# A change to a kernel

A Trainium2 kernel in raw Bass. Each change is traced through the code before it is run; then its result is given, and at the end why.

## The inputs

From the reference program:

~~~python
D_MODEL = 1024
BATCH = 1
SEQ = 1024
DEPTH = 2
DEC_BATCH = 8
DEC_SEQ = 1
PAST_LEN = 1024
PAGE_SIZE = 128
N_A = DEPTH // 2
N_B = DEPTH - N_A
M_HEADS = 4
M_DK = 128
M_DV = 256
M_CHUNK = 64
M_IN = 2 * M_HEADS * M_DK + 2 * M_HEADS * M_DV + 2 * M_HEADS
D_FF = 2816
CONV_W = 3
MLA_HEADS = 16
Q_LORA = 384
KV_LORA = 256
QK_NOPE = 64
QK_ROPE = 32
V_HEAD = 64
ROPE_THETA = 10000.0
Q_BLOCK = 128
ATT_SCALE = (QK_NOPE + QK_ROPE) ** -0.5
EPS = 1e-6
kernel_name = 'yoco_mlstm_mla_convffn_adaln_step'
~~~

The reference program's inputs, by name, type and shape:

~~~text
x_prompt: float32 [1, 1024, 1024]
x_sample: float32 [8, 1, 1024]
state_mlstm_C: float32 [1, 8, 4, 128, 256]
state_mlstm_n: float32 [1, 8, 4, 128]
state_mlstm_m: float32 [1, 8, 4]
state_conv: float32 [2, 8, 2, 2816]
cache_ckv: float32 [80, 128, 256]
cache_kpe: float32 [80, 128, 32]
page_table: int32 [8, 8]
c_prompt: float32 [1, 1024]
c_sample: float32 [8, 1024]
g_norm1: float32 [2, 1024]
g_norm2: float32 [2, 1024]
w_ada: float32 [2, 1024, 6144]
b_ada: float32 [2, 6144]
w_up: float32 [2, 1024, 5632]
w_conv: float32 [2, 3, 2816]
b_conv: float32 [2, 2816]
w_down: float32 [2, 2816, 1024]
w_m_in: float32 [1, 1024, 3080]
b_m_gates: float32 [1, 8]
g_m_head: float32 [1, 4, 256]
w_m_out: float32 [1, 1024, 1024]
g_kv_in: float32 [1024]
w_ada_kv: float32 [1024, 2048]
b_ada_kv: float32 [2048]
w_dkv: float32 [1024, 288]
g_kv: float32 [256]
w_uk: float32 [256, 16, 64]
w_uv: float32 [256, 16, 64]
w_dq: float32 [1, 1024, 384]
g_q: float32 [1, 384]
w_uq: float32 [1, 384, 1536]
w_o: float32 [1, 1024, 1024]
g_final: float32 [1024]
~~~

## The kernel

This version passes the check below. Parts that the changes do not touch are left out, as marked.

~~~python
from contextlib import ExitStack, contextmanager
import concourse.bass as bass
from concourse import mybir
F32 = mybir.dt.float32
F32R = mybir.dt.float32r
I32 = mybir.dt.int32
ALU = mybir.AluOpType
ACT = mybir.ActivationFunctionType
AX = mybir.AxisListType
P = 128
D = 1024
KT = D // P
SEQ = 1024
NS = 8
NT = SEQ + NS
CH = NT // 3
NC9 = NS + 1
HEADS = 4
DV = 256
NCK = SEQ // P
NF = 2816 // P
EPS = 1e-6
MH = 16
KVL = 256
ATT_SCALE = float(64 + 32) ** -0.5
SH1, SC1, GT1, SH2, SC2, GT2 = 0, 8, 16, 24, 32, 40
MODL = 48
SHKV, SCKV = 96, 104
NMOD = 112
G_HEAD, GPH = 4, 3
# ... lines 31 to 37 stand in the diff
U_PAIR = U_DQ + 3
UPP = 6
U_FF1 = U_PAIR + 4 * UPP
T_N0 = 0
# ... lines 42 to 48 stand in the diff
T_N2 = T_FF0 + FF_FILLS
T_DKV = T_N2 + 1
T_DQ = T_DKV + 3
# ... lines 52 to 54 left out
GS = 4
# ... lines 56 to 104 left out
class Steps:
    def __init__(self, eng, sem):
        self.eng, self.sem, self.base, self.k, self.i, self.per = eng, sem, 0, 0, None, 0
    def done(self, ins):
        ins.then_inc(self.sem, 1)
        self.k += 1
    def sync(self):
        at = self.base + self.k
        self.eng.wait_ge(self.sem, at if self.i is None else self.i * self.per + at)
    def link(self, ins):
        self.done(ins)
        self.sync()
# ... lines 117 to 119 left out
        self.k, self.per = 0, per
# ... lines 121 to 129 left out
def program(nc, t, ctx):
# ... lines 131 to 134 left out
    def slot(T):
        s = 3 * (T % 2)
        return ps[:, s:s + 3, 0:CH]
    def flat(T, n, off=0):
        o = 1536 * (T % 2) + off
        return psf[:, o:o + n]
    START, LIMIT = 16512, 229344
    class Region:
        def __init__(self, at):
            self.at = at
        def __call__(self, name, shape, dt=F32):
            n = 4
            for d in shape[1:]:
                n *= d
            n = (n + 31) // 32 * 32
            out = nc.alloc_sbuf_tensor_at(name, shape, dt, offset=self.at)
            self.at += n
            assert self.at <= LIMIT, (name, self.at, LIMIT)
            return out
    R = Region(START)
    x = R("x", [P, KT, NT])
    raw = [R(f"w_raw{j}", [P, KT, P]) for j in range(2)]
    hi = [R(f"w_hi{j}", [P, KT, P], F32R) for j in range(2)]
    lo = [R(f"w_lo{j}", [P, KT, P], F32R) for j in range(2)]
# ... lines 159 to 166 left out
    ident = R("ident", [P, P])
    ones = R("ones", [P, P])
    nsm = R("norm_samples", [P, KT, NS])
    eps = R("eps", [P, 1])
    tmp = R("x_samples_add", [P, KT, NS])
    ln_now = R("ln_now", [P, 1])
    BASE = R.at
    R = Region(BASE)
    hnh_m, hnl_m = R("hn_head_m", [P, KT, NT], F32R), R("hn_rest_m", [P, KT, NT], F32R)
# ... lines 176 to 186 stand in the diff
    o_bc = R.at
    bc = R("row_bcast", [P, 2, NT])
    cs = R("state_s", [P, NS, DV])
    caug = R("state_p", [P, DV + 1])
# ... lines 191 to 195 left out
    kiw, prod = R("kiw", [P, NS]), R("prod", [P, NS])
    vs = R("v_rows", [NS, DV])
    sd, sh, sq2 = R("s_den", [P, 2, NS]), R("s_h", [P, 2, NS]), R("s_sq", [P, 2, NS])
    sv, hv, hd = R("s_var", [P, 2, NS]), R("h_var", [P, 3, NCK]), R("h_den", [P, 2, NCK])
# ... lines 200 to 214 left out
    M = dict(hnh=hnh_m, hnl=hnl_m, qT=nbuf_m[:, 0:NT], kT=nbuf_m[:, NT:2 * NT],
             vT=nbuf_m[:, 2 * NT:4 * NT].rearrange("p (j n) -> p j n", j=2),
             of=nbuf_m[:, 0:2 * NT].rearrange("p (j n) -> p j n", j=2),
             so=nbuf_m[:, 2 * NT:4 * NT].rearrange("p (j n) -> p j n", j=2),
             dm=dm, p=p_, wk=wk, qw=qw, oh=oh, ol=ol, hs=hs, va=va, bc=bc, cs=cs, caug=caug, ns=ns_,
             bs=bs, cols=cols, colh=colh, cmask=cmask, kiw=kiw, prod=prod, vs=vs, sd=sd, sh=sh,
             sq2=sq2, sv=sv, hv=hv, hd=hd, gh=gh, ghl=ghl, bg=bg, m0=m0, mp=mp, g=g_, li=li, lf=lf,
             m=m_, b=b_, t3=t3, rows=rows, reset=reset, tmp=tmp,
             act_per=22, dve_per=PER["dve_m"])
    B0 = dict(hnh=hnh_m, hnl=hnl_m, acc=acc_m, rstd=rstd_m,
              sq=[nbuf_m[:, 0:1024], nbuf_m[:, 1024:2048]],
              xr=nbuf_m[:, 0:2048].rearrange("p (j n) -> p j n", j=2),
              hf=nbuf_m[:, 2048:4096].rearrange("p (j n) -> p j n", j=2))
# ... lines 228 to 237 stand in the diff
    def ffn_buffers(n):
        R = Region(BASE)
        d = {}
        d["hnh"], d["hnl"] = R(f"hn_head_f{n}", [P, KT, NT], F32R), R(f"hn_rest_f{n}", [P, KT, NT], F32R)
# ... lines 242 to 258 left out
    R = Region(BASE)
    B1 = dict(F0, sq=[R(f"norm_squares_f0{k}", [P, SEQ]) for k in range(2)], acc=R("norm_sum_f0", [P, NT]))
    R = Region(BASE)
# ... lines 262 to 285 left out
    R = Region(o_L)
    sq_l = [R(f"norm_squares_l{k}", [P, SEQ]) for k in range(2)]
    B2 = dict(BL, sq=sq_l, acc=R("norm_sum_l", [P, NT]))
    R = Region(o_L)
# ... lines 290 to 312 left out
    R = Region(Q.at)
# ... lines 314 to 356 left out
    w_split = sem("w_split")
# ... lines 358 to 361 left out
    a_free = sem("a_free")
    act_step = sem("act_step")
    dve_step = sem("dve_step")
    full = sem("full")
# ... lines 366 to 383 left out
    samp_dve = sem("samp_dve")
    c_full = sem("c_full")
    c_upd = sem("c_upd")
# ... lines 387 to 389 left out
    hho_ready = sem("hho_ready")
# ... lines 391 to 400 left out
    oh_ready = sem("oh_ready")
# ... lines 402 to 441 left out
    a0_loaded = [sem(f"a0_loaded{g}") for g in range(G_HEAD)]
    free = [sem("free0"), sem("free1")]
    kv_loaded = [[sem(f"kv_loaded{b}{s}") for s in range(GS)] for b in range(2)]
    A = Steps(nc.scalar, act_step)
    def fl(eng, T, i=0, tper=0):
        eng.wait_ge(full, T + 1 + i * tper)
    def ev(eng, T, i=0, tper=0):
        eng.wait_ge(free[T % 2], T // 2 + 1 + i * (tper // 2))
# ... lines 450 to 459 stand in the diff
        pool, s = nc.gpsimd, ring(u + per)
        pool.wait_ge(w_loaded[u % 2], (u // 2 + 1) * 16 + i * (per // 2 * 16))
        if free_fill is not None:
            fl(pool, free_fill, i, tper)
        for k in range(0, n, 2):
            ins = pool.tensor_tensor(hi[s][:, k:k + 2, :], raw[u % 2][:, k:k + 2, :],
                                     ones[:, :].unsqueeze(1).to_broadcast([P, 2, P]), ALU.mult)
        ins.then_inc(w_head, 1)
        pool.wait_ge(w_head, u + 1 + i * per)
        for k in range(0, n, 2):
            ins = pool.tensor_tensor(lo[s][:, k:k + 2, :], raw[u % 2][:, k:k + 2, :],
# ... lines 471 to 479 stand in the diff
        at = u + i * per
        nc.sync.dma_start(araw[u % 2][:, :, :], t["ada_units"][bass.ds(at, 1)]
                          .rearrange("a p k c -> p (a k) c")).then_inc(a_loaded[u % 2], 16)
    def pe_ada_units(g, parts, bank, i=0, per=0, before=None):
        pe = nc.tensor
        if 0 in parts and before is not None:
            pe.wait_ge(a_free, before + i * per)
        for a in parts:
            pe.wait_ge(a_loaded[a % 2], (2 * (g - G_HEAD) + a // 2 + 1) * 16 + i * (per * 32))
# ... lines 489 to 497 left out
    def pe_ada_start(g):
        pe = nc.tensor
        if g >= 2:
            pe.wait_ge(a_free, g - 1)
# ... lines 502 to 504 left out
    def dve_ada_rows(g, bank, i=0, per=0):
        nc.vector.wait_ge(a_used, 4 * g + 4 + i * (per * 4))
        nc.vector.tensor_copy(ada_rows[g >= G_FF - 1][:, bank - 6, :], ps[:, bank, :]).then_inc(a_rows, 1)
    def pe_ada_turn(g, bank, i=0, per=0):
        pe = nc.tensor
        pe.wait_ge(a_rows, g + 1 + i * per)
# ... lines 511 to 514 left out
    def dve_ada(g, bank, i=0, per=0):
        dve = nc.vector
        dve.wait_ge(a_turned, g + 1 + i * per)
        at = 4 * g + i * (4 * per)
        dve.tensor_tensor(mod[:, bass.ds(at, 4), :],
                          ps[:, bank, 0:4 * NC9].rearrange("p (n c) -> p n c", c=NC9),
                          b_ada[:, bass.ds(at, 4)].unsqueeze(2).to_broadcast([P, 4, NC9]),
                          ALU.add).then_inc(a_free, 1)
    def products(out, wh, wl, xh, xl, cols, first, last):
        for p_, (w, v) in enumerate(((wh, xh), (wh, xl), (wl, xh))):
# ... lines 525 to 529 left out
    def pe_up(u, i, per, T, tper, xh, xl, wait_k=None, part_used=None, between=None):
        pe, s = nc.tensor, ring(u + per)
        pe.wait_ge(w_split, u + 1 + i * per)
        take(T, i, tper)
        for kt in range(KT):
            if wait_k is not None:
                pe.wait_ge(hn_ready, wait_k + kt)
            mm = products(lambda c: slot(T)[:, c, :], hi[s][:, kt, :], lo[s][:, kt, :],
                          xh[:, kt, :], xl[:, kt, :], THIRDS, kt == 0, kt == KT - 1)
            if part_used is not None and kt < KT - 1:
                mm.then_inc(part_used, 1)
            if between is not None and kt < KT - 1:
                between(kt)
        mm.then_inc(full, 1)
    def pe_up_two(u, T, xh, xl, wait_k, samples=0):
        pe, s = nc.tensor, (ring(u), ring(u + 1))
        pe.wait_ge(w_split, u + 2)
        for g in range(2):
            take(T + g)
        for kt in range(KT):
            pe.wait_ge(hn_ready, wait_k + max(kt, samples))
            for g in range(2):
                mm = products(lambda c: slot(T + g)[:, c, :], hi[s[g]][:, kt, :], lo[s[g]][:, kt, :],
                              xh[:, kt, :], xl[:, kt, :], THIRDS, kt == 0, kt == KT - 1)
# ... lines 554 to 560 stand in the diff
                if m == 0 and tile_ready is not None:
                    tile_ready(j)
                mm = products(lambda c: slot(T + m)[:, c, :], hi[ring(u + per)][:, m, :],
                              lo[ring(u + per)][:, m, :], xh, xl, THIRDS, j == 0, j == len(us) - 1)
            mm.then_inc(full, 1)
    def dve_add_down(T, i, tper, gate, tmp):
        dve = nc.vector
        for m in range(KT):
            fl(dve, T + m, i, tper)
            g = mod[:, gate + m, 0:1]
            v = slot(T + m)
            dve.scalar_tensor_tensor(x[:, m, 0:2 * CH].rearrange("p (c n) -> p c n", n=CH),
                                     v[:, 0:2, :], g,
                                     x[:, m, 0:2 * CH].rearrange("p (c n) -> p c n", n=CH),
                                     ALU.mult, ALU.add)
            dve.scalar_tensor_tensor(x[:, m, 2 * CH:SEQ], v[:, 2, 0:SEQ - 2 * CH], g,
                                     x[:, m, 2 * CH:SEQ], ALU.mult, ALU.add).then_inc(x_done, 1)
            dve.tensor_tensor(tmp[:, m, :], v[:, 2, SEQ - 2 * CH:CH], mod[:, gate + m, 1:NC9],
                              ALU.mult).then_inc(free[(T + m) % 2], 1)
        ev(dve, T + KT - 1, i, tper)
        dve.tensor_tensor(x[:, :, SEQ:NT], x[:, :, SEQ:NT], tmp[:, :, :], ALU.add)\
           .then_inc(x_done, 1)
    def act_squares(n, x_final, B):
        act = nc.scalar
        for k in range(KT):
            x_final(k)
            used = 6 * n + (0 if k < 2 else max(1, k - 2))
            if used:
                act.wait_ge(sq_used, used)
            act.activation(B["sq"][k % 2][:, :], x[:, k, 0:SEQ], ACT.Square).then_inc(sq_ready, 1)
        if n != 3:
            act_squares_samples(x_final)
    def act_squares_samples(x_final):
        x_final(KT)
        nc.scalar.activation(nsm[:, :, :], x[:, :, SEQ:NT], ACT.Square).then_inc(sq_ready, 1)
# ... lines 596 to 629 left out
    def act_rstd(T, width, dst):
# ... lines 631 to 633 left out
        A.link(act.activation(dst, flat(T, NT), ACT.Ln, scale=1.0 / width, bias=eps[:, 0:1]))
        act.activation(dst, dst, ACT.Exp, scale=-0.5).then_inc(free[T % 2], 1)
    def dve_norm_out(n, T, gain, scale_tile, shift_tile, B, S, used=None, keep=False, between=None):
        dve = nc.vector
        hnh, hnl, xr, hf, rstd = B["hnh"], B["hnl"], B["xr"], B["hf"], B["rstd"]
# ... lines 639 to 666 left out
    def act_norm_out(n, shift_tile, B, used=None):
        act = nc.scalar
        for k in range(KT):
# ... lines 670 to 674 left out
            if k >= 2:
                act.wait_ge(hn_ready, 9 * n + k - (used is not None and k <= 4))
# ... lines 677 to 680 left out
            act.activation(B["hnh"][:, k, 0:SEQ], B["hf"][:, k % 2, :], ACT.Copy).then_inc(hf_ready, 1)
# ... lines 682 to 717 left out
    def pe_ffn(n, U, T, F, ada):
        pe = nc.tensor
        hnh, hnl, hh, hl = F["hnh"], F["hnl"], F["hh"], F["hl"]
# ... lines 721 to 749 left out
    def conv_tile(S_dve, F, f, i, T, tper, hbase):
# ... lines 751 to 771 left out
        dve.tensor_tensor(ht[:, f, :].rearrange("p (c n) -> p c n", n=CH),
                          si[:, :].rearrange("p (c n) -> p c n", n=CH), slot(T + 1),
                          ALU.mult).then_inc(free[(T + 1) % 2], 1)
# ... lines 775 to 778 left out
    def dve_ffn(S, n, layer, T, F, gate, ada):
# ... lines 780 to 804 left out
        per = 2 + 14 + 1
# ... lines 806 to 810 left out
    def act_ffn(n, layer, T, F):
        act = nc.scalar
        hbase = 22 * layer
        def tile(f, i, T2, tper, first):
# ... lines 815 to 821 left out
            act.activation(F["aext"][:, f, 2:].rearrange("p (c n) -> p c n", n=CH), slot(T2), ACT.Copy)\
               .then_inc(free[T2 % 2], 1)
# ... lines 824 to 826 left out
            if not first:
                fl(act, T + 13 - 12, i, 12)
            act.activation(F["hh"][:, f, :], F["htmp"][:, f, :], ACT.Copy).then_inc(hh_ready, 1)
        for f in range(2):
            tile(f, 0, T + 2 * f, 0, True)
        with act.Fori(1, 11) as i:
# ... lines 833 to 841 stand in the diff
        for k in range(4):
            load_unit(U_HEAD + k)
            if k:
                for a in range(2):
                    load_ada(4 * G_HEAD + 2 * (k - 1) + a)
# ... lines 847 to 852 left out
        def head_loads(h):
            rs = t["row_scratch"][bass.ds(h, 1)]
            sp.dma_start(bc[:, :, :], rs[:, 0:2, :].to_broadcast([P, 2, NT])).then_inc(head_loaded, 16)
            sp.dma_start(bs[:, :], rs[:, 2, SEQ:NT].to_broadcast([P, NS])).then_inc(head_loaded, 16)
# ... lines 857 to 860 left out
        def head_outs(h):
            sp.dma_start(t["C_prompt"][bass.ds(h, 1)].rearrange("h d v -> d (h v)"), M["caug"][:, 0:DV])\
              .then_inc(head_out, 16)
            sp.dma_start(t["n_prompt"][bass.ds(h, 1)].rearrange("h d v -> d (h v)"), M["caug"][:, DV:DV + 1])\
              .then_inc(head_out, 16)
            sp.dma_start(t["C_sample"][bass.ds(h, 1)].rearrange("h b d v -> d (h b) v"), M["cs"][:, :, :])\
# ... lines 867 to 913 stand in the diff
        S.done(dve.memset(t3[:, :], 0.0))
        fl(dve, T_GATES)
        v = slot(T_GATES)
        c3 = lambda a: a.rearrange("p (c n) -> p c n", n=CH)
        S.done(dve.tensor_scalar(c3(li[:, :]), v[0:HEADS], M["bg"][:, 0:1], None, ALU.add))
        dve.tensor_copy(c3(g[:, :]), v[64:64 + HEADS]).then_inc(free[T_GATES % 2], 1)
# ... lines 920 to 934 left out
        ck = lambda a: a.rearrange("p (c n) -> p c n", n=P)
# ... lines 936 to 946 left out
        dve.tensor_copy(M["cols"][:, :, :, :].rearrange("p h q c -> p c q h"),
                        flat(T_COLS, SEQ).rearrange("p (c q z) -> p c q z", c=NCK, z=32)[:, :, 0:3, 0:HEADS])\
           .then_inc(free[T_COLS % 2], 1)
# ... lines 950 to 965 left out
    def pe_mlstm(M):
        pe = nc.tensor
        hnh, hnl = M["hnh"], M["hnl"]
        pe_up_two(U_GATES, T_GATES, hnh, hnl, 2)
        qT, kT, vT, va, p_, wk, qw, ca, hs = (M[n] for n in ("qT", "kT", "vT", "va", "p", "wk", "qw", "caug", "hs"))
        ck = lambda a, c: a[:, c * P:(c + 1) * P]
        def cols():
            pe.wait_ge(rows_ready, 1)
            take(T_COLS)
            for c in range(NCK):
                mm = pe.transpose(flat(T_COLS, 96, c * P), M["t3"][:, c * P:(c + 1) * P], ident[0:96, 0:96])
# ... lines 977 to 1018 stand in the diff
            def sample_rows(g):
# ... lines 1020 to 1041 stand in the diff
                if kt:
                    chunk(kt - 1)
# ... lines 1044 to 1074 stand in the diff
        def head(h):
            T = head_fill(h)
            c3 = lambda a: a.rearrange("p (c n) -> p c n", n=CH)
# ... lines 1078 to 1083 stand in the diff
            evac(1, M["kT"][:, :])
            evac(2, M["vT"][:, 0, :])
# ... lines 1086 to 1099 stand in the diff
                                     scale=M["bc"][:, 1, SEQ + b:SEQ + b + 1])
                if b < NS - 1:
                    A.done(ins)
                else:
# ... lines 1104 to 1117 stand in the diff
            act.wait_ge(hvar_ready, 1 + h)
            act.activation(M["hv"][:, 2, :], M["hv"][:, 1, :], ACT.Sqrt, bias=eps[:, 0:1])\
# ... lines 1120 to 1129 stand in the diff
            head(h)
    def dve_mlstm(S, M):
        dve = nc.vector
        gate_rows(S, M)
        ev(dve, T_COLS)
        def head(h):
            T = head_fill(h)
# ... lines 1137 to 1144 stand in the diff
                if c < NCK - 1:
# ... lines 1146 to 1152 stand in the diff
            q_s, k_s = M["qT"][:, SEQ:NT], M["kT"][:, SEQ:NT]
            S.done(dve.tensor_tensor(M["kiw"][:, :], k_s, bc[:, 0, SEQ:NT], ALU.mult))
            S.link(dve.tensor_tensor(ns[:, :], ns[:, :], bc[:, 1, SEQ:NT], ALU.mult))
            S.link(dve.tensor_tensor(ns[:, :], ns[:, :], M["kiw"][:, :], ALU.add))
            S.done(dve.tensor_tensor(M["prod"][:, :], ns[:, :], q_s, ALU.mult))
# ... lines 1158 to 1174 stand in the diff
                dve.wait_ge(c_upd, c + 1 + 8 * h)
# ... lines 1176 to 1193 stand in the diff
                    else:
                        ins.then_inc(samp_dve, 1)
            S.sync()
            dve.sem_inc(samp_dve, 1)
            hs, hd, hv = M["hs"], M["hd"], M["hv"]
            S.link(dve.scalar_tensor_tensor(hd[:, 0, :], hs[:, :, DV], -1.0, hs[:, :, DV], ALU.mult, ALU.max))
# ... lines 1200 to 1205 left out
            S.link(dve.reciprocal(hd[:, 0, :], hv[:, 2, :]))
            S.link(dve.tensor_tensor(hd[:, 0, :], hd[:, 0, :], hd[:, 1, :], ALU.mult))
            dve.tensor_tensor(hs[:, :, 0:DV], hs[:, :, 0:DV],
                              hd[:, 0, :].unsqueeze(2).to_broadcast([P, NCK, DV]), ALU.mult)\
# ... lines 1210 to 1237 stand in the diff
                ev(dve, T2, h, TPH)
                S.sync()
                dve.sem_inc(of_ready, 1)
            for j in range(2):
# ... lines 1242 to 1255 stand in the diff
    AUG = [slice(96, 104), slice(32, 40)]
    ROT = [slice(64, 96), slice(0, 32)]
    HALF = [slice(0, 64), slice(64, P)]
# ... lines 1259 to 1261 left out
    def ring_take(step):
        F = AT[step]
# ... lines 1264 to 1279 left out
    def pool_split(name, after):
# ... lines 1281 to 1286 left out
        pool.tensor_tensor(h_, r_, ones[:, :].unsqueeze(1).to_broadcast([P, n, P]), ALU.mult).then_inc(w_head, 1)
        pool.wait_ge(w_head, u + 1)
        pool.tensor_tensor(l_, r_, h_.bitcast(F32), ALU.subtract).then_inc(w_split, 1)
    def split_done(eng, name):
        eng.wait_ge(w_split, U_PAIR + UNIT_AT[name] + 1)
# ... lines 1292 to 1368 left out
    def sp_mla():
# ... lines 1370 to 1372 left out
        for pos, name in enumerate(SPLIT_UNITS):
# ... lines 1374 to 1381 left out
            nc.sync.wait_ge(w_split, u - 1)
# ... lines 1383 to 1389 left out
        for r, T, sums in ((3, T_CKN, L["ck_sum"]), (4, T_QN, L["cq_sum"])):
# ... lines 1391 to 1406 left out
    def latent_split(S, T, raw_, tiles, gcol, rstd, xh, xl, first):
# ... lines 1408 to 1412 left out
        for k in range(tiles):
            dve.wait_ge(lat_head, first + k + 1)
# ... lines 1415 to 1417 left out
    def act_latent_raw(T, raw_, tiles):
        act = nc.scalar
        for k in range(tiles):
            fl(act, T + k)
            act.activation(raw_[:, k, :].rearrange("p (c n) -> p c n", n=CH), slot(T + k), ACT.Copy)\
               .then_inc(free[(T + k) % 2], 1)
# ... lines 1424 to 1429 left out
    def dve_latent(S, B, L):
        dve = nc.vector
        T = T_DKV + 2
        cos, sin, ta, tb = L["cos"], L["sin"], L["ta0"], L["tb0"]
        c3 = lambda a: a.rearrange("p (c n) -> p c n", n=CH)
# ... lines 1435 to 1652 left out
    def dve_attention(S, L, N):
# ... lines 1654 to 1667 left out
        def normalize(h):
# ... lines 1669 to 1673 left out
            for half in range(2):
                ins = dve.tensor_tensor(at[HALF[e], :, half, :],
# ... lines 1676 to 1697 left out
        def query_rests(p):
            for e in range(2):
                dve.wait_ge(q_head, 2 * p + e + 1)
                ins = dve.scalar_tensor_tensor(ql[e][HALF[e], :], ring_slot(("queries", p))[HALF[e]], ATT_SCALE,
# ... lines 1702 to 1706 left out
        def key_rests(p):
            for e in range(2):
                dve.wait_ge(k_head, 2 * p + e + 1)
                ins = dve.tensor_tensor(kl[e][HALF[e], :], ring_slot(("keys", p))[HALF[e]],
# ... lines 1711 to 1725 left out
        def evict(step):
            F = AT.get(step)
# ... lines 1728 to 1821 left out
        T = TS["q_latent",]
# ... lines 1823 to 1829 left out
        T = TS["q_turned",]
# ... lines 1831 to 1909 left out
        for p_ in range(8):
# ... lines 1911 to 1928 left out
    def turned_copy(eng, name, Z):
        T = TS[name]
        fl(eng, T)
        dst = Z["kT"][:, 0:SEQ] if name[0] == "rotated" else Z["cT"][name[2]][:, name[3], 0:SEQ]
        ins = eng.tensor_copy(dst, flat(T, SEQ)) if eng is nc.vector else eng.activation(dst, flat(T, SEQ), ACT.Copy)
# ... lines 1934 to 1955 left out
    def dve_samples(S, Z, L, N):
# ... lines 1957 to 1965 left out
        T = TS["q_latent",]
        fl(dve, T)
        dve.tensor_copy(Z["qx"][:, :], flat(T, SEQ)).then_inc(free[T % 2], 1)
        T = TS["q_turned",]
# ... lines 1970 to 1978 left out
                S.done(dve.tensor_copy(Z["kT"][QUARTER[s], SEQ:SEQ + 1], L["kps"][:, at:at + 1]))
# ... lines 1980 to 2000 left out
            dve.tensor_scalar(Z["ol"][:, :], ps[:, 6 + b, 0:KVL], Z["ri"][:, b:b + 1], None, ALU.mult)\
               .then_inc(z_ol, 1)
        def turned_out(b):
            dve.wait_ge(z_ot, b + 1)
            v = ps[:, 6 + b, Z_OT:Z_OT + KVL].rearrange("p (a s w) -> p a s w", a=2, s=GS)[:, :, :, 0:MH]
            for a in range(2):
                ins = dve.tensor_copy(Z["olT"][:, a, :, GS * b:GS * b + GS].rearrange("p h s -> p s h"), v[:, a])
# ... lines 2008 to 2031 left out
        at = Z["at"][:, 0:KT * NS].rearrange("p (k b) -> p k b", b=NS)
# ... lines 2033 to 2149 left out
        S = Steps(dve, dve_step)
# ... lines 2151 to 2189 left out
def kernel(**a):
# ... lines 2191 to 2207 left out
    units = [up(wg)]
# ... lines 2209 to 2228 left out
    for i in range(4):
        for pp in range(2):
            hs = slice(4 * i + 2 * pp, 4 * i + 2 * pp + 2)
# ... lines 2232 to 2244 left out
    ada = [groups(a["w_ada"][0]), groups(a["w_ada"][1]), groups(a["w_ada_kv"]), up(a["w_o"][0])]
# ... lines 2246 to 2292 left out
    ck = tr(r["ckv_out"], (2, 1, 0)).reshape(1032, 256)
# ... lines 2294 to 2301 left out
~~~

## The check

Each version is built for the chip and then run in the instruction-level simulator with its race detector on. The run must end, and the outputs must be finite and agree with the reference within bounds. A version can fail by a data race, a semaphore race, a deadlock, NaN or inf, wrong values, a read of memory that it has not written, or a refusal by the build. The simulator fills memory that was never written with NaN and refuses most reads of bytes that still belong to an earlier tile.

## Change 1, to the kernel above

~~~diff
--- before.py
+++ after.py
@@ -31,7 +31,10 @@
 G_FF = G_HEAD + GPH * HEADS
 U_GATES = 0
 U_HEAD, UPH = 1, 8
-U_FF0 = U_HEAD + HEADS * UPH
+U_LOOP = U_HEAD - 2
+UQ, UK, UW1, UV0, UV1, UW0, UO0, UO1 = range(UPH)
+U_LAST = U_LOOP + HEADS * UPH
+U_FF0 = U_LAST + 2
 FF_UNITS = 3 * NF
 U_DKV = U_FF0 + FF_UNITS
 U_DQ = U_DKV + 3
@@ -42,7 +45,10 @@
 T_GATES = 1
 T_HEAD, TPH = 3, 22
 T_COLS = T_HEAD + 2
-T_N1 = T_HEAD + HEADS * TPH
+K_DOWN, K_TURN, K_QK, K_O0, K_CHUNK, K_O1, K_SAMP, K_HS = 4, 12, 15, 16, 17, 18, 19, 20
+T_LOOP = T_HEAD - KT
+T_LAST = T_LOOP + HEADS * TPH
+T_N1 = T_LAST + KT
 T_FF0 = T_N1 + 1
 TPF = 12
 FF_FILLS = 4 + 10 * TPF + 8
@@ -176,11 +182,14 @@
     o_nbuf = R.at
     nbuf_m = R("norm_buf_m", [P, 4160])
     o_pair = R.at
-    dm, p_ = R("decay", [P, NCK, P]), R("p_m", [P, SEQ])
-    wk, qw = R("wk", [P, NCK, P]), R("qw", [P, SEQ])
-    R.at = o_pair
-    oh, ol = R("o_head", [P, 2, NT], F32R), R("o_rest", [P, 2, NT], F32R)
+    dm, qw = R("decay", [P, NCK, P]), R("qw", [P, SEQ])
+    o_late = R.at
+    p_, wk = R("p_m", [P, SEQ]), R("wk", [P, NCK, P])
+    R.at = o_late
+    ol = R("o_rest", [P, 2, NT], F32R)
+    R.at = o_pair + 16512
     o_hs = R.at
+    oh = Region(o_hs)("o_head", [P, 2, NT], F32R)
     hs = R("h_tokens", [P, NCK, DV + 1])
     o_va = R.at
     va = R("v_aug", [P, NCK, DV + 1])
@@ -228,10 +237,14 @@
     R = Region(LIMIT - 2 * 4 * KT * P)
     hi.append(R("w_hi2", [P, KT, P], F32R))
     lo.append(R("w_lo2", [P, KT, P], F32R))
-    R = Region(o_va)
+    R = Region(o_hs + 8256)
     hi.append(R("w_hi3", [P, KT, P], F32R))
     lo.append(R("w_lo3", [P, KT, P], F32R))
     assert R.at <= o_bc
+    R = Region(o_pair)
+    hi.append(R("w_hi4", [P, KT, P], F32R))
+    lo.append(R("w_lo4", [P, KT, P], F32R))
+    assert R.at <= o_late
     TOP = LIMIT - 2 * 4 * KT * P
     ada_rows.append(Region(TOP - 4096)("ada_rows_f", [P, 2, 512]))
     araw0 = Region(BASE)("ada_raw_start", [P, 4 * G_HEAD, KT, P])
@@ -450,10 +463,10 @@
     def take(T, i=0, tper=0):
         if not (isinstance(i, int) and T // 2 + i * (tper // 2) == 0):
             nc.tensor.wait_ge(free[T % 2], T // 2 + i * (tper // 2))
-    def load_unit(u, i=0, per=0, n=KT):
+    def load_unit(u, i=0, per=0, n=KT, at=0):
         if not (isinstance(i, int) and u + i * per < 2):
             nc.sync.wait_ge(w_split, u - 1 + i * per)
-        at = u + i * per
+        at = u + at + i * per
         nc.sync.dma_start(raw[u % 2][:, 0:n, :], t["w_units"][bass.ds(at, 1), :, 0:n, :]
                           .rearrange("a p k c -> p (a k) c")).then_inc(w_loaded[u % 2], 16)
     def split_unit(u, i, per, free_fill, tper, n=KT):
@@ -471,9 +484,11 @@
                                      hi[s][:, k:k + 2, :].bitcast(F32), ALU.subtract)
         ins.then_inc(w_split, 1)
     def ring(u):
-        if u < U_FF0:
-            return [0, 1, 0, 1, 0, 0, 1, 0, 3][0 if u == U_GATES else 1 + (u - U_HEAD) % UPH]
-        return (u - U_FF0) % 3
+        if u < U_LOOP + UPH:
+            return [0, 1, 0, 1, 0, 0, 1][u]
+        if u < U_LAST:
+            return [4, 0, 3, 1, 0, 1, 0, 1][(u - U_LOOP) % UPH]
+        return [0, 3][u - U_LAST] if u < U_FF0 else (u - U_FF0) % 3
     def load_ada(u, i=0, per=0):
         if not (isinstance(i, int) and u + i * per < 4 * G_HEAD + 2):
             nc.sync.wait_ge(a_used, u - 1 + i * per)
@@ -554,7 +569,7 @@
                 if kt == KT - 1:
                     mm.then_inc(full, 1)
     def pe_down(us, i, per, T, tper, tiles, tile_ready=None):
-        nc.tensor.wait_ge(w_split, us[-1] + 1 + i * per)
+        nc.tensor.wait_ge(w_split, max(us) + 1 + i * per)
         for m in range(KT):
             take(T + m, i, tper)
             for j, (u, (xh, xl)) in enumerate(zip(us, tiles)):
@@ -833,9 +848,13 @@
             for f in range(2):
                 tile(f, i, T + 4 + 10 * f - 12, 12, False)
     def head_fill(h):
-        if isinstance(h, int) and h == 0:
-            return lambda k: T_HEAD + k - (k < 3)
-        return lambda k: T_HEAD + k
+        if isinstance(h, int):
+            return lambda k: T_HEAD + k - (k < 3) if k < K_DOWN else T_LOOP + k
+        return lambda k: T_LOOP + k
+    def head_unit(h, k):
+        if isinstance(h, int):
+            return U_HEAD + {UQ: 0, UK: 1, UV0: 2, UV1: 3, UO0: 4, UO1: 5}[k], 0
+        return U_LOOP + k, UPH
     def sp_mlstm(M):
         sp = nc.sync
         rows, bc, bs = M["rows"], M["bc"], M["bs"]
@@ -867,47 +886,51 @@
               .then_inc(head_out, 16)
             sp.dma_start(t["n_sample"][bass.ds(h, 1)].rearrange("h d b -> d (h b)"), M["ns"][:, :])\
               .then_inc(head_out, 16)
-        def units(h, ks):
-            for k in ks:
-                load_unit(U_HEAD + k, h, UPH)
-        def ada(h, ks):
-            for k in ks:
+        def unit(h, k):
+            load_unit(U_LOOP + k, h, UPH, at={UQ: 2, UK: 2, UW1: -1, UV0: 1, UV1: 1, UW0: -5, UO0: 0, UO1: 0}[k])
+        def ada(h, j):
+            for k in range(2 * j, 2 * j + 2):
                 load_ada(4 * G_HEAD + k, h, 4 * GPH)
-        def rest_of_head(h, ks):
-            for k in ks:
-                units(h, [k])
-                ada(h, range(2 * k - 2, 2 * k))
         head_loads(0)
-        rest_of_head(0, range(4, 7))
-        units(0, [7])
+        for k in range(2):
+            load_unit(U_HEAD + 4 + k)
+            ada(0, 3 + k)
         with sp.Fori(1, HEADS) as h:
-            units(h, range(2))
-            ada(h, range(2))
+            unit(h, UQ)
+            for k in range(2):
+                load_ada(4 * G_HEAD - 2 + k, h, 4 * GPH)
+            unit(h, UK)
+            unit(h, UW1)
             sp.wait_ge(head_free, h)
             head_outs(h - 1)
+            unit(h, UV0)
             sp.wait_ge(head_out, 64 * h)
             head_loads(h)
-            rest_of_head(h, range(2, 7))
-            units(h, [7])
+            ada(h, 0)
+            for j, k in enumerate((UV1, UW0, UO0, UO1)):
+                unit(h, k)
+                ada(h, 1 + j)
+        for k in range(2):
+            load_unit(U_LAST + k)
+        for k in range(2):
+            load_ada(4 * G_HEAD + 4 * GPH * HEADS - 2 + k)
         sp.wait_ge(head_free, HEADS)
         head_outs(HEADS - 1)
         sp.wait_ge(head_out, 64 * HEADS)
     def pool_mlstm():
-        used = [T_HEAD + f for f in (11 - TPH, -1, 0, 1, 3, 2, 8, 9)]
-        used0 = [None, T_GATES, head_fill(0)(0), head_fill(0)(1), head_fill(0)(3), head_fill(0)(2)] + used[6:]
-        def units(h, ks, shift=0):
-            for k in ks:
-                at = used0 if isinstance(h, int) and h + shift == 0 else used
-                split_unit(U_HEAD + shift * UPH + k, h, UPH, at[k] + shift * TPH, TPH)
         split_unit(0, 0, 0, None, 0)
         split_unit(U_HEAD, 0, 0, None, 0)
         split_unit(U_HEAD + 1, 0, 0, T_GATES, 0)
-        units(0, range(2, UPH))
-        units(0, range(2), 1)
-        with nc.gpsimd.Fori(1, HEADS - 1) as h:
-            units(h, range(2, UPH))
-            units(h, range(2), 1)
-        units(HEADS - 1, range(2, UPH))
+        first = head_fill(0)
+        for u, k in ((2, 0), (3, 1), (4, 3), (5, 2)):
+            split_unit(U_HEAD + u, 0, 0, first(k), 0)
+        used = {UQ: K_CHUNK - TPH, UK: K_O0 - TPH, UW1: K_CHUNK - TPH, UV0: K_O1 - TPH, UV1: 1, UW0: 2, UO0: 3,
+                UO1: K_DOWN + KT - 1}
+        with nc.gpsimd.Fori(1, HEADS) as h:
+            for k in range(UPH):
+                split_unit(U_LOOP + k, h, UPH, T_LOOP + used[k], TPH)
+        split_unit(U_LAST, 0, 0, T_LAST - TPH + K_O0, 0)
+        split_unit(U_LAST + 1, 0, 0, T_LAST - TPH + K_CHUNK, 0)
     def gate_rows(S, M):
         dve = nc.vector
         g, li, lf, m, b, rows, t3 = M["g"], M["li"], M["lf"], M["m"], M["b"], M["rows"], M["t3"]
@@ -977,42 +1000,46 @@
             mm.then_inc(full, 1)
         def head(h):
             T = head_fill(h)
-            for k in range(4):
+            for k, unit in enumerate((UQ, UK, UV0, UV1)):
                 if k or not isinstance(h, int):
-                    pe_up(U_HEAD + k, h, UPH, T(k), TPH, hnh, hnl)
+                    u, per = head_unit(h, unit)
+                    pe_up(u, h, per, T(k), TPH, hnh, hnl)
                 if isinstance(h, int) and k == 2:
                     cols()
                 if k == 3:
                     pe_ada_turn(G_HEAD, 6, h, GPH)
                 pe_ada_units(G_HEAD + k // 2, range(2 * (k % 2), 2 * (k % 2) + 2), 6 + k // 2, h, GPH,
                              G_HEAD if k == 0 else None)
-            for k, src in ((4, kT[:, :]), (5, vT[:, 0, :]), (6, vT[:, 1, :])):
-                ev(pe, T(k - 3), h, TPH)
+            if not isinstance(h, int):
+                o_down([U_LOOP + UW0, U_LOOP + UW1], h, UPH, T(K_DOWN), TPH)
+            for n, src in enumerate((kT[:, :], vT[:, 0, :], vT[:, 1, :])):
+                k = K_TURN + n
+                ev(pe, T(1 + n), h, TPH)
                 take(T(k), h, TPH)
                 for c in range(NCK):
                     mm = pe.transpose(flat(T(k), P, c * P), ck(src, c), ident[:, :])
-                if k == 6:
+                if n == 2:
                     for j in range(2):
-                        mm = pe.transpose(flat(T(6), P, 1024 + j * P)[0:NS], vT[:, j, SEQ:NT], ident[:, :])
+                        mm = pe.transpose(flat(T(k), P, 1024 + j * P)[0:NS], vT[:, j, SEQ:NT], ident[:, :])
                 mm.then_inc(full, 1)
             ev(pe, T(0), h, TPH)
-            take(T(7), h, TPH)
+            take(T(K_QK), h, TPH)
             for c in range(NCK):
-                mm = pe.matmul(flat(T(7), P, c * P), ck(kT, c), ck(qT, c), start=True, stop=True)
+                mm = pe.matmul(flat(T(K_QK), P, c * P), ck(kT, c), ck(qT, c), start=True, stop=True)
             mm.then_inc(full, 1)
             pe_ada_turn(G_HEAD + 1, 7, h, GPH)
             def chunk(c):
                 if c == 0:
-                    for k in (4, 5, 6, 7):
+                    for k in range(K_TURN, K_QK + 1):
                         ev(pe, T(k), h, TPH)
                     pe.wait_ge(qw_ready, 1 + h)
-                    take(T(9), h, TPH)
+                    take(T(K_CHUNK), h, TPH)
                 if c >= 2:
                     pe.wait_ge(h_free, c - 1 + 8 * h)
-                H = flat(T(9), DV + 1, 512 * (c % 2))
+                H = flat(T(K_CHUNK), DV + 1, 512 * (c % 2))
                 pe.matmul(H, ck(p_, c), va[:, c, :], start=True, stop=False)
                 pe.wait_ge(c_upd, 1 + c + 8 * h)
-                pe.matmul(flat(T(9), DV + 1, 1024), wk[:, c, :], va[:, c, :], start=True, stop=True)\
+                pe.matmul(flat(T(K_CHUNK), DV + 1, 1024), wk[:, c, :], va[:, c, :], start=True, stop=True)\
                   .then_inc(c_full, 1)
                 mm = pe.matmul(H, ck(qw, c), ca[:, :], start=False, stop=True)
                 mm.then_inc(full if c == NCK - 1 else h_full, 1)
@@ -1020,22 +1047,22 @@
                 pe.wait_ge(samp_dve, 1 + g + 5 * h)
                 for b in range(4):
                     bb = 4 * g + b
-                    mm = pe.matmul(flat(T(11), DV, b * DV), ident[0:NS, bb:bb + 1].to_broadcast([NS, P]),
+                    mm = pe.matmul(flat(T(K_SAMP), DV, b * DV), ident[0:NS, bb:bb + 1].to_broadcast([NS, P]),
                                    M["vs"][:, :], start=True, stop=True)
                 mm.then_inc(samp_pe, 1)
             def sample_products():
                 pe.wait_ge(samp_dve, 4 + 5 * h)
-                pe.matmul(flat(T(11), NS, 1024), ones[:, :], M["prod"][:, :], start=True, stop=True)
+                pe.matmul(flat(T(K_SAMP), NS, 1024), ones[:, :], M["prod"][:, :], start=True, stop=True)
                 for j in range(2):
                     for b in range(NS):
                         o = 1024 + NS + j * NS + b
-                        mm = pe.matmul(flat(T(11), 1, o), M["cs"][:, b, j * P:(j + 1) * P],
+                        mm = pe.matmul(flat(T(K_SAMP), 1, o), M["cs"][:, b, j * P:(j + 1) * P],
                                        qT[:, SEQ + b:SEQ + b + 1], start=True, stop=True)
                 mm.then_inc(samp_pe, 1)
             def sample_squares():
                 pe.wait_ge(samp_dve, 5 + 5 * h)
                 for j in range(2):
-                    mm = pe.matmul(flat(T(11), NS, 1024 + 64), ones[:, :], M["sq2"][:, j, :],
+                    mm = pe.matmul(flat(T(K_SAMP), NS, 1024 + 64), ones[:, :], M["sq2"][:, j, :],
                                    start=(j == 0), stop=(j == 1))
                 mm.then_inc(full, 1)
             def beside_o0(kt):
@@ -1044,31 +1071,35 @@
             def beside_o1(kt):
                 if kt in (0, 2):
                     if kt == 0:
-                        take(T(11), h, TPH)
+                        take(T(K_SAMP), h, TPH)
                     sample_rows(kt // 2)
                 elif kt == 4:
                     sample_products()
                 elif kt == 6:
                     sample_squares()
-            pe_up(U_HEAD + 4, h, UPH, T(8), TPH, hnh, hnl, between=beside_o0)
+            u, per = head_unit(h, UO0)
+            pe_up(u, h, per, T(K_O0), TPH, hnh, hnl, between=beside_o0)
             pe_ada_units(G_HEAD + 2, range(2), 6, h, GPH, G_HEAD + 1)
             chunk(NCK - 2)
             chunk(NCK - 1)
-            pe_up(U_HEAD + 5, h, UPH, T(10), TPH, hnh, hnl, between=beside_o1)
+            u, per = head_unit(h, UO1)
+            pe_up(u, h, per, T(K_O1), TPH, hnh, hnl, between=beside_o1)
             pe_ada_units(G_HEAD + 2, range(2, 4), 6, h, GPH)
             pe.wait_ge(hs_ready, 1 + h)
             for j in range(2):
-                take(T(13 - j), h, TPH)
+                k = K_HS + 1 - j
+                take(T(k), h, TPH)
                 for c in range(NCK):
-                    mm = pe.transpose(flat(T(13 - j), P, c * P), hs[:, c, j * P:(j + 1) * P], ident[:, :])
+                    mm = pe.transpose(flat(T(k), P, c * P), hs[:, c, j * P:(j + 1) * P], ident[:, :])
                 mm.then_inc(full, 1)
-            pe_down([U_HEAD + 6, U_HEAD + 7], h, UPH, T(14), TPH,
-                    [(M["oh"][:, j, :], M["ol"][:, j, :]) for j in range(2)],
-                    lambda j: pe.wait_ge(hho_ready, 1 + j + 2 * h))
             pe_ada_turn(G_HEAD + 2, 6, h, GPH)
+        def o_down(us, h, per, T, tper):
+            pe_down(us, h, per, T, tper, [(M["oh"][:, j, :], M["ol"][:, j, :]) for j in range(2)],
+                    lambda j: pe.wait_ge(hho_ready, j - 1 + 2 * h))
         head(0)
         with pe.Fori(1, HEADS) as h:
             head(h)
+        o_down([U_LAST, U_LAST + 1], HEADS, 0, T_LAST, 0)
     def act_mlstm(M):
         act = nc.scalar
         act_rows(M, False)
@@ -1078,6 +1109,8 @@
             def evac(k, dst, func=ACT.Copy, **kw):
                 fl(act, T(k), h, TPH)
                 act.activation(c3(dst), slot(T(k)), func, **kw).then_inc(free[T(k) % 2], 1)
+            if not isinstance(h, int):
+                act.wait_ge(hho_ready, 2 * h)
             evac(0, M["qT"][:, :], scale=float(P) ** -0.5)
             if isinstance(h, int):
                 act_rows(M, True)
@@ -1086,14 +1119,14 @@
             evac(3, M["vT"][:, 1, :])
             act.wait_ge(dm_ready, 1 + h)
             act.activation(M["dm"][:, :, :], M["dm"][:, :, :], ACT.Exp).then_inc(decay_ready, 1)
-            fl(act, T(4), h, TPH)
+            fl(act, T(K_TURN), h, TPH)
             for c in range(NCK):
-                ins = act.activation(M["wk"][:, c, :], flat(T(4), P, c * P), ACT.Copy,
+                ins = act.activation(M["wk"][:, c, :], flat(T(K_TURN), P, c * P), ACT.Copy,
                                      scale=M["colh"][:, 1, c:c + 1])
                 if c < NCK - 1:
                     A.done(ins)
                 else:
-                    ins.then_inc(free[T(4) % 2], 1)
+                    ins.then_inc(free[T(K_TURN) % 2], 1)
             act.wait_ge(head_loaded, 64 + 64 * h)
             for b in range(NS):
                 ins = act.activation(M["cs"][:, b, :], M["cs"][:, b, :], ACT.Copy,
@@ -1104,14 +1137,14 @@
                     ins.then_inc(cs_scaled, 1)
             for c in range(NCK):
                 if c == NCK - 2:
-                    evac(8, M["so"][:, 0, :], ACT.Sigmoid)
+                    evac(K_O0, M["so"][:, 0, :], ACT.Sigmoid)
                 if c < NCK - 1:
                     act.wait_ge(h_full, c + 1 + 7 * h)
                 else:
-                    fl(act, T(9), h, TPH)
-                A.link(act.activation(M["hs"][:, c, 0:DV], flat(T(9), DV, 512 * (c % 2)), ACT.Square,
+                    fl(act, T(K_CHUNK), h, TPH)
+                A.link(act.activation(M["hs"][:, c, 0:DV], flat(T(K_CHUNK), DV, 512 * (c % 2)), ACT.Square,
                                       accum_out=M["hv"][:, 0, c:c + 1]))
-                act.activation(M["hs"][:, c, :], flat(T(9), DV + 1, 512 * (c % 2)), ACT.Copy)\
+                act.activation(M["hs"][:, c, :], flat(T(K_CHUNK), DV + 1, 512 * (c % 2)), ACT.Copy)\
                    .then_inc(h_free, 1)
             act.activation(M["hv"][:, 1, :], M["hv"][:, 0, :], ACT.Sqrt, scale=1.0 / DV)\
                .then_inc(hsq_ready, 1)
@@ -1120,10 +1153,12 @@
                .then_inc(hdev_ready, 1)
             act.wait_ge(samp_var, 1 + h)
             act.activation(M["sv"][:, 1, :], M["sv"][:, 0, :], ACT.Sqrt).then_inc(samp_dev, 1)
-            fl(act, T(11), h, TPH)
-            act.activation(c3(M["so"][:, 1, :]), slot(T(10)), ACT.Sigmoid).then_inc(free[T(10) % 2], 1)
+            fl(act, T(K_SAMP), h, TPH)
+            act.activation(c3(M["so"][:, 1, :]), slot(T(K_O1)), ACT.Sigmoid).then_inc(free[T(K_O1) % 2], 1)
             for j in range(2):
                 act.wait_ge(of_ready, j + 1 + 2 * h)
+                if j == 0:
+                    fl(act, T(K_HS + 1), h, TPH)
                 act.activation(M["oh"][:, j, :], M["of"][:, j, :], ACT.Copy).then_inc(oh_ready, 1)
         head(0)
         with A.loop(1, HEADS, M["act_per"]) as h:
@@ -1137,8 +1172,8 @@
             bc, colh, caug, cs, ns = M["bc"], M["colh"], M["caug"], M["cs"], M["ns"]
             dve.wait_ge(head_loaded, 64 + 64 * h)
             S.link(dve.tensor_copy(colh[:, :, :], M["cols"][:, bass.ds(h, 1), :, :]))
-            S.done(dve.memset(M["va"][:, :, DV:DV + 1], 1.0))
             dve.memset(caug[:, :], 0.0).then_inc(c_upd, 1)
+            ev(dve, T(0), h, TPH)
             for c in range(NCK):
                 ins = dve.scalar_tensor_tensor(M["dm"][:, c, :], bc[:, 0, c * P:(c + 1) * P],
                                                colh[:, 0, c:c + 1], M["cmask"][:, :], ALU.add, ALU.min)
@@ -1146,7 +1181,6 @@
                     S.done(ins)
                 else:
                     ins.then_inc(dm_ready, 1)
-            ev(dve, T(0), h, TPH)
             dve.tensor_tensor(M["qw"][:, :], M["qT"][:, 0:SEQ], bc[:, 1, 0:SEQ], ALU.mult)\
                .then_inc(qw_ready, 1)
             ev(dve, T(1), h, TPH)
@@ -1158,17 +1192,21 @@
             dve_ada_rows(G_HEAD, 6, h, GPH)
             dve_ada(G_HEAD, 6, h, GPH)
             dve_ada_rows(G_HEAD + 1, 7, h, GPH)
+            if not isinstance(h, int):
+                dve_add_down(T(K_DOWN), h, TPH, GT1, M["tmp"])
+            S.done(dve.memset(M["va"][:, :, DV:DV + 1], 1.0))
             for j in range(2):
-                fl(dve, T(5 + j), h, TPH)
+                k = K_TURN + 1 + j
+                fl(dve, T(k), h, TPH)
                 if j:
-                    dve.tensor_copy(M["vs"][:, :], flat(T(6), DV, 1024)[0:NS]).then_inc(samp_dve, 1)
+                    dve.tensor_copy(M["vs"][:, :], flat(T(k), DV, 1024)[0:NS]).then_inc(samp_dve, 1)
                 dve.tensor_copy(M["va"][:, :, j * P:(j + 1) * P],
-                                flat(T(5 + j), SEQ).rearrange("p (c n) -> p c n", n=P))\
-                   .then_inc(free[T(5 + j) % 2], 1)
-            fl(dve, T(7), h, TPH)
+                                flat(T(k), SEQ).rearrange("p (c n) -> p c n", n=P))\
+                   .then_inc(free[T(k) % 2], 1)
+            fl(dve, T(K_QK), h, TPH)
             dve.wait_ge(decay_ready, 1 + h)
-            dve.tensor_tensor(M["p"][:, :], flat(T(7), SEQ), M["dm"][:, :, :].rearrange("p c n -> p (c n)"),
-                              ALU.mult).then_inc(free[T(7) % 2], 1)
+            dve.tensor_tensor(M["p"][:, :], flat(T(K_QK), SEQ), M["dm"][:, :, :].rearrange("p c n -> p (c n)"),
+                              ALU.mult).then_inc(free[T(K_QK) % 2], 1)
             dve_ada(G_HEAD + 1, 7, h, GPH)
             for c in range(NCK):
                 dve.wait_ge(c_full, c + 1 + 8 * h)
@@ -1176,18 +1214,18 @@
                 if c < NCK - 1:
                     dve.wait_ge(h_full, c + 1 + 7 * h)
                 else:
-                    fl(dve, T(9), h, TPH)
+                    fl(dve, T(K_CHUNK), h, TPH)
                     dve.wait_ge(h_free, NCK + 8 * h)
                 w = bc[:, 1, (c + 1) * P - 1:(c + 1) * P]
-                dve.scalar_tensor_tensor(caug[:, :], caug[:, :], w, flat(T(9), DV + 1, 1024),
+                dve.scalar_tensor_tensor(caug[:, :], caug[:, :], w, flat(T(K_CHUNK), DV + 1, 1024),
                                          ALU.mult, ALU.add)\
-                   .then_inc(c_upd if c < NCK - 1 else free[T(9) % 2], 1)
+                   .then_inc(c_upd if c < NCK - 1 else free[T(K_CHUNK) % 2], 1)
             dve.wait_ge(cs_scaled, 1 + h)
             for g in range(2):
                 dve.wait_ge(samp_pe, 1 + g + 3 * h)
                 for b in range(4):
                     bb = 4 * g + b
-                    ins = dve.scalar_tensor_tensor(cs[:, bb, :], flat(T(11), DV, b * DV),
+                    ins = dve.scalar_tensor_tensor(cs[:, bb, :], flat(T(K_SAMP), DV, b * DV),
                                                    M["kiw"][:, bb:bb + 1], cs[:, bb, :], ALU.mult, ALU.add)
                     if b < 3:
                         S.done(ins)
@@ -1210,28 +1248,29 @@
                .then_inc(hs_ready, 1)
             dve.wait_ge(samp_pe, 3 + 3 * h)
             sd, sh = M["sd"], M["sh"]
-            S.link(dve.tensor_copy(sd[:, 1, :], flat(T(11), NS, 1024)))
+            S.link(dve.tensor_copy(sd[:, 1, :], flat(T(K_SAMP), NS, 1024)))
             S.link(dve.scalar_tensor_tensor(sd[:, 0, :], sd[:, 1, :], -1.0, sd[:, 1, :], ALU.mult, ALU.max))
             S.link(dve.tensor_tensor(sd[:, 0, :], sd[:, 0, :], M["bs"][:, :], ALU.max))
             S.link(dve.reciprocal(sd[:, 1, :], sd[:, 0, :]))
-            S.link(dve.tensor_tensor(sh[:, :, :], flat(T(11), 2 * NS, 1024 + NS)
+            S.link(dve.tensor_tensor(sh[:, :, :], flat(T(K_SAMP), 2 * NS, 1024 + NS)
                                      .rearrange("p (j b) -> p j b", b=NS),
                                      sd[:, 1:2, :].to_broadcast([P, 2, NS]), ALU.mult))
             dve.tensor_tensor(M["sq2"][:, :, :], sh[:, :, :], sh[:, :, :], ALU.mult).then_inc(samp_dve, 1)
-            fl(dve, T(10), h, TPH)
-            dve.tensor_scalar(M["sv"][:, 0, :], flat(T(11), NS, 1024 + 64), 1.0 / DV, EPS, ALU.mult, ALU.add)\
+            fl(dve, T(K_O1), h, TPH)
+            dve.tensor_scalar(M["sv"][:, 0, :], flat(T(K_SAMP), NS, 1024 + 64), 1.0 / DV, EPS, ALU.mult, ALU.add)\
                .then_inc(samp_var, 1)
+            dve_ada_rows(G_HEAD + 2, 6, h, GPH)
             dve.wait_ge(samp_dev, 1 + h)
-            dve.reciprocal(sd[:, 1, :], M["sv"][:, 1, :]).then_inc(free[T(11) % 2], 1)
-            ev(dve, T(11), h, TPH)
+            dve.reciprocal(sd[:, 1, :], M["sv"][:, 1, :]).then_inc(free[T(K_SAMP) % 2], 1)
+            ev(dve, T(K_SAMP), h, TPH)
             S.link(dve.tensor_tensor(sh[:, :, :], sh[:, :, :], sd[:, 1:2, :].to_broadcast([P, 2, NS]), ALU.mult))
             S.link(dve.tensor_copy(M["ghl"][:, :], M["gh"][:, bass.ds(h, 1), :]))
             for j in range(2):
-                of, T2 = M["of"], T(13 - j)
-                ev(dve, T(8 + 2 * j), h, TPH)
+                of, T2 = M["of"], T(K_HS + 1 - j)
+                ev(dve, T(K_O0 + 2 * j), h, TPH)
                 S.done(dve.scalar_tensor_tensor(of[:, j, SEQ:NT], sh[:, j, :], M["ghl"][:, j:j + 1],
                                                 M["so"][:, j, SEQ:NT], ALU.mult, ALU.mult))
-                fl(dve, T(12 + j), h, TPH)
+                fl(dve, T(K_HS + j), h, TPH)
                 dve.scalar_tensor_tensor(of[:, j, 0:SEQ], flat(T2, SEQ), M["ghl"][:, j:j + 1],
                                          M["so"][:, j, 0:SEQ], ALU.mult, ALU.mult)\
                    .then_inc(free[T2 % 2], 1)
@@ -1242,14 +1281,13 @@
                 dve.wait_ge(oh_ready, j + 1 + 2 * h)
                 dve.tensor_tensor(M["ol"][:, j, :], M["of"][:, j, :], M["oh"][:, j, :].bitcast(F32),
                                   ALU.subtract).then_inc(hho_ready, 1)
-            dve_ada_rows(G_HEAD + 2, 6, h, GPH)
             dve.sem_inc(head_free, 1)
-            dve.wait_ge(a_free, G_HEAD + 2 + h * GPH)
-            dve_add_down(T(14), h, TPH, GT1, M["tmp"])
             dve_ada(G_HEAD + 2, 6, h, GPH)
+            dve.wait_ge(a_free, G_HEAD + GPH + h * GPH)
         head(0)
         with S.loop(1, HEADS, M["dve_per"]) as h:
             head(h)
+        dve_add_down(T_LAST, 0, 0, GT1, M["tmp"])
     HALVES = [(0, 512), (512, 1024)]
     ROWS = [slice(0, 104), slice(0, P)]
     MAX_ROWS = [slice(0, 96), slice(0, P)]
~~~

### Trace

1. Hunks in order.
- Constants: `U_LOOP = -1`, `U_LAST = 31`, `U_FF0 = 33`; `T_LOOP = -5`, `T_LAST = 83`, `T_N1 = 91`; named K_ fills.
- SBUF: `dm`, `qw` first; `p_`, `wk` share bytes with `ol`; `oh` shares with `hs`; ring 3 moves to `o_hs + 8256`; ring 4 covers `dm`/`qw`.
- `load_unit` gains `at`; `ring` has a new table; `pe_down` waits on `max(us)`.
- `head_fill`, `head_unit`: fill and unit maps.
- SP and Pool: new orders for weights, ada units, `head_free`, `head_out`.
- PE: head h-1's down product moves into head h, fills 4..11; the last stands after the loop.
- ACT: new waits on `hho_ready` and fill `K_HS + 1`.
- DVE: `ev(T(0))` earlier, `va` memset later, down add and ada rows moved.

2. Fill numbers. Head 0 takes 2, 3, 4, cols 5, 6, then `T_LOOP + 12..21` = 7..16. Head 1 takes 17..38, head 3 takes 61..82, and the last down 83..90. The old kernel also reached 91 for `T_N1`. Does a negative T break parity? `-5 % 2 = 1`, matching fill 17; `take` gives `-3 + 11 = 8 = 17 // 2`. `full` and `free` counts therefore stay contiguous.

3. Unit numbers. Head 0 uses 1..6; head 1 uses 7..14; head 3 uses 23..30; then 31, 32. DRAM rows for h=1: UQ `-1+2+8 = 9`, UK 10, UW1 `1-1+8 = 8` (head 0's W1), UV0 11, UV1 12, UW0 `4-5+8 = 7` (head 0's W0), UO0 13, UO1 14. The last two read 31 and 32. All 32 head rows are met once. For unit 7 the Pool wait is `(-1//2+1)*16 + 64 = 64`, the fourth load into raw[1] (1, 3, 5, 7). These agree.

4. Is a ring slot overwritten early? Head 0: unit 2 in slot 0 waits for gates, unit 3 in slot 1 for fill 2, unit 4 in slot 0 for fill 3, unit 5 in slot 0 for fill 6, unit 6 in slot 1 for fill 4. In the loop UK follows O0, UV0 follows O1, UV1 follows UK (T(1)), UW0 follows UV0 (T(2)), UO0 follows UV1 (T(3)), and UO1 follows UW0, waiting for `K_DOWN + KT - 1`. Unit 31 waits for 77 and unit 32 for 78, the last O0 and chunk fills. Each wait names the last user, except that UV0's count is met by the sample squares, before O1's own increment; UV0's load, which SP issues after `head_free`, orders it behind O1. The split and the PE both index `ring(u + per)`. `max(us)+1+8h` at h=1 is 13, so units 9 and 12 are both split.

5. Bytes from `o_pair`: `dm` 0..4096, `qw` ..8192, `p_` ..12288, `wk` ..16384, `ol` 8192..16448, `hs` at 16512. From `o_hs`: `oh` 0..8256, `hs` 0..8224, `va` 8224..16448, ring 3 8256..16448. Thus `oh` covers 32 bytes of `va`, but ring 3 starts after `oh` and its assert is met exactly, since `va` ends there.

6. Can ring 4 meet `dm` or `qw`? Pool writes UQ after the previous chunk fill. PE's `chunk(0)` waited for the `K_QK` release, which follows DVE's read of `dm`; the final chunk has read `qw`. In head h, DVE writes `dm` only after `ev(dve, T(0))`, which follows ACT's wait for the full Q product. Writing `qw` comes later on DVE. Closed in both directions.

7. Can ring 3 or `oh` meet `hs` or `va`? UW1 waits for the previous chunk fill, so all `va` reads are over. `va` is next written after `dve_add_down`, hence after all eight down fills. Its ones column is written before two `va` copies whose releases PE awaits; VectorE is a strict FIFO, and the kernel's reciprocal and step waits further order the head. ACT writes `oh` after `fl(act, T(K_HS + 1))`: at h=0 that is full 17, after both transposes 16 and 15 in their issue order. The next `hs` write follows a chunk, which PE issues after the down. The Trainium skill's tensor engine page states MATMULs complete in program order. Closed.

8. Can `ol` meet `p_` or `wk`? `ol` is written after DVE saw the whole chunk fill. It is read by the down; `wk` then waits for K_TURN and `p_` for K_QK, both PE fills after the down. Closed.

9. `of` shares bytes with `qT` and `kT`. Without the old down gap, ACT might overwrite it before DVE forms `ol`. The line `act.wait_ge(hho_ready, 2 * h)` closes this: two increments per earlier head. `o_down` waits `j - 1 + 2h`: 1 and 2 at h=1, 7 and 8 at the end, matching production.

10. Does SP starve anyone? Ada units before the loop reach 25. h=1 loads 26, 27, then 28..37; h=3 ends at 61; 62 and 63 follow. Unit 26 waits `a_used >= 25`, met after head 0's O0. It precedes SP's wait on `head_free`, so DVE's moved `dve_ada_rows(G_HEAD + 2)` can finish. In head 1, ada 34 waits 33, PE's third product, whose V0 unit 10 is already loaded; UO1 waits for 13 splits, unit 12, which needs T(2). Unit 14's split waits for the down, already fed by 9 and 12. No cycle appears.

11. Ada banks: rows for G+2 are read after `a_used`; PE's turn waits for `a_rows`. The next head's bank 6 write waits `a_free >= 4 + 3h`. DVE's end wait is `7 + 3h`, its own third increment. Gate columns 16..23 come from groups 4 and 5 in head 0, before the first down in head 1. Closed.

12. Do `bc` and `caug` survive `head_free`? That increment follows the chunk, sample and output work with its step waits; the moved rows and `dve_ada` touch neither. SP still waits `head_out` before loading, and DVE waits `head_loaded` before its memset. DVE and ACT step counts per head do not change.

13. The last down uses slots 0 and 3, as the old last pair did; O1 still has fill 79, so later ring reuse finds the same fill numbers. The following norm buffers at BASE lie over the mLSTM normalized inputs, not over `oh`. The FFN Pool lines are left out.

14. No failure follows from the printed lines. The riskiest access is `oh` over `hs` and the edge of `va`, closed by ACT's new `fl(act, T(K_HS + 1), h, TPH)` and the `va` copies after `dve_add_down`. The forecast is a pass.

Verdict before the run: it passes the check (chance of passing: 86 in 100).

### Result

The version passed the check. It also gave the right result on a Trainium2 chip.

## Why change 1 passed

A near version failed with a data race:

~~~text
RaceCondition: Single-core race (core 0)
WRITE(norm_buf_m_73) without proper synchronization with prior op READ(norm_buf_m_73) which is DVE instruction #121, but this WRITE is only synchronized with DVE instructions through #120.
Prior Instruction I-12931 : DVE TensorTensor wait:S[oh_ready]>=1 out=[dt.float32r@o_rest_78_set:[[2064, 128], [1, 1032]]] in=[dt.float32@norm_buf_m_73_set:[[4160, 128], [1, 1032]], dt.float32@o_head_79_set:[[2064, 128], [1, 1032]]] op=AluOpType.subtract  update:S[hho_ready]++1
[cut]
~~~

From that version to this one:

~~~diff
--- before.py
+++ after.py
@@ -1110,4 +1110,6 @@
                 fl(act, T(k), h, TPH)
                 act.activation(c3(dst), slot(T(k)), func, **kw).then_inc(free[T(k) % 2], 1)
+            if not isinstance(h, int):
+                act.wait_ge(hho_ready, 2 * h)
             evac(0, M["qT"][:, :], scale=float(P) ** -0.5)
             if isinstance(h, int):
~~~

The riskiest place is `norm_buf_m`. `of` is `nbuf_m[:, 0:2 * NT]`, the same bytes as `qT` and `kT`. DVE reads `of` when it forms `ol`, and ACT writes `qT` in `evac(0, ...)` of the next head. In the kernel before the change, PE issued `pe_down` inside the head, after waiting on `hho_ready`. The next Q product came later in PE order, so its `full` count implied that both subtractions were done.

The change puts the Q product of head h ahead of the down product of head h-1, so that implication is gone. `act.wait_ge(hho_ready, 2 * h)` restores it: two subtractions per earlier head, so 2 at h=1.

The near version lacks exactly this wait. Its message names the prior read: the DVE subtract with `wait:S[oh_ready]>=1`, which is j=0 of head 0, `update:S[hho_ready]++1`. It says that the write is ordered only through DVE #120, one short of #121. The message does not name the writer; likely it is ACT's `evac(0, ...)` in head 1.

The rule comes from the code and the message: a write over bytes that another engine still has to read needs a wait from which the end of that read follows, here a wait on the reader's own increment. The full version passed in the simulator and was right on the chip. The near version on a chip: not run.

The trace in hindsight. The forecast was right. Step 9 decided it, although step 14 called `oh` over `hs` the riskiest access. Step 7 is false in "the kernel's reciprocal and step waits further order the head": the reciprocals and the first printed step wait after the `va` memset come after DVE's chunk loop, too late for PE's reads of the ones column. What stands between is that the memset precedes the two `va` copies on DVE's queue, and PE awaits their releases; the pass settles this for the simulator, and the correct chip result fits. Step 13 rested partly on left-out lines for the feed-forward buffers and Pool work; the pass shows no fault there. The recounted fills, units, bytes and semaphore values hold.

To carry over. When a product is deferred past the next head's first product, list every wait that later work inherited from it, and check that each engine overwriting shared bytes still waits for the last reader, directly or through another engine.
